# A change to a kernel

A Trainium2 kernel in raw Bass. Each change is traced through the code before it is run; then its result is given, and at the end why.

## The inputs

From the reference program:

~~~python
D_MODEL = 2048
BATCH = 1
SEQ = 512
DEPTH = 1
MEM_LEN = 256
A_HEADS = 6
A_HEAD_DIM = 128
A_KV_RANK = 256
IDX_HEADS = 16
IDX_DIM = 64
TOPK_MAX = 256
Q_BLOCK = 128
B_HEADS = 12
B_KV_HEADS = 2
B_HEAD_DIM = 64
WINDOW = 128
BAND_BLOCK = 128
C_HEADS = 4
C_HEAD_DIM = 128
NUM_BUCKETS = 32
MAX_DISTANCE = 128
EPS = 1e-6
A_WIDTH = A_HEADS * A_HEAD_DIM
B_WIDTH = B_HEADS * B_HEAD_DIM
B_KV_WIDTH = B_KV_HEADS * B_HEAD_DIM
C_WIDTH = C_HEADS * C_HEAD_DIM
N_BRANCH = 3
IN_SIZES = (A_WIDTH, A_KV_RANK, IDX_HEADS * IDX_DIM, IDX_DIM, IDX_HEADS, A_WIDTH,
            B_WIDTH, B_KV_WIDTH, B_KV_WIDTH, B_WIDTH,
            C_WIDTH, C_WIDTH,
            N_BRANCH * D_MODEL)
IN_COLS = sum(IN_SIZES)
HEAD_DIM = 64
MIX_WIDTH = D_MODEL
N_HEADS_A = (MIX_WIDTH // 2) // HEAD_DIM
N_HEADS_B = (MIX_WIDTH // 2) // HEAD_DIM
WIDTH_A = N_HEADS_A * HEAD_DIM
WIDTH_B = N_HEADS_B * HEAD_DIM
IN_WIDTH = 4 * WIDTH_A + 4 * WIDTH_B
T5_MAX_DISTANCE = 1024
GRID_W = 64
NA_ROWS = 8
def setup_inputs(seed=0):
    out = dict(first_inputs(seed))
    for name, value in second_inputs(seed + 1).items():
        if name != "x":
            out[name + "_2"] = value
    return out
def setup_inputs(seed=0):
    import zlib
    import numpy as np
    out = dict(_drawn_inputs(seed))
    spreads = {}
    factors = {'norm_g': 4.299,
     'kv_norm_g': 8.0,
     'idx_k_ln_g': 7.492,
     'idx_k_ln_b': 8.0,
     'q_norm_a': 8.0,
     'k_norm_a': 8.0,
     'q_norm_b': 8.0,
     'k_norm_b': 8.0,
     'sinks_b': 27.52,
     'mem_norm_g': 8.0,
     'q_norm_c': 8.0,
     'k_norm_c': 8.0,
     'gate_bias': 8.0,
     't5_bias_2': 7.757,
     'na_rpb_2': 6.154,
     'ln_bias_2': 2.842}
    for name, (base, spread) in spreads.items():
        noise = np.random.default_rng([zlib.crc32(name.encode()), seed]).standard_normal(out[name].shape)
        drawn = base * np.exp(spread * noise) if base else spread * noise
        out[name] = __import__('jax').numpy.asarray(drawn.astype(out[name].dtype))
    for name, factor in factors.items():
        out[name] = (out[name] * factor).astype(out[name].dtype)
    return out
~~~

## The kernel

This version passes the check below. Parts that the changes do not touch are left out, as marked.

~~~python
from contextlib import ExitStack
import numpy as np
import concourse.bass as bass
from concourse import mybir
F32 = mybir.dt.float32
F32R = mybir.dt.float32r
ACT = mybir.ActivationFunctionType
ALU = mybir.AluOpType
AX = mybir.AxisListType
P = 128
D, T, MEM = 2048, 512, 256
KT = D // P
# ... lines 13 to 28 left out
G_UP, G_WO, G_IN2, G_OUT2 = 52, 60, 68, 100
# ... lines 30 to 37 left out
CON = {}
# ... lines 39 to 43 left out
BLK_START = (0, 8, 24, 32)
# ... lines 45 to 82 left out
    for half in range(2):
# ... lines 84 to 88 left out
    for cb in range(4):
# ... lines 90 to 94 left out
def build_kernel(nc, wst, xt_in, mem_in, par_in, con_in, pos_in, tab1_in, tab2_in, rpb_in, lng_in, lnb_in, out):
# ... lines 96 to 101 left out
    o_d = nc.dram_tensor("o_d", [16, P, T], F32).ap()
    mix_d = nc.dram_tensor("mix_d", [24, P, 2 * T], F32).ap()
# ... lines 104 to 109 stand in the diff
    rows_n = nc.dram_tensor("rows_n", [HEADS_2, COPIES, ROW_2], F32)
    ctx = ExitStack()
    with ctx:
# ... lines 113 to 117 left out
        def sb_at(name, shape, at, dt=F32):
            return nc.alloc_sbuf_tensor_at(name, shape, dt, offset=at)
        def sem(name):
            return ctx.enter_context(nc.semaphore(name))
        KB = 1024
        W_AT, RA, RB, Y = region(48 * KB), region(64 * KB), region(64 * KB), region(0)
# ... lines 124 to 127 left out
        act_b = [sb_at(f"act_b{i}", [P, KT, T], RB + 32 * KB * i, F32R) for i in range(2)]
# ... lines 129 to 169 left out
        bb1 = [sb_at(f"bb1{i}", [P, 2 * ROW_B - P], RB + 24 * KB + 3 * KB * i) for i in range(2)]
# ... lines 171 to 185 stand in the diff
        ln_b = sb_at("ln_b", [P, D], RA + 40 * KB)
        w_hi_x = [sb_at("w_hi_x0", [P, CK * GC], RA + 48 * KB, F32R), sb_at("w_hi_x1", [P, CK * GC], Y, F32R)]
# ... lines 188 to 191 left out
        prob = sb_at("prob", [P, 4, T], Y + 8 * KB)
        prob_t = [sb_at(f"prob_t{i}", [P, 4, P], Y + 16 * KB + 2 * KB * i) for i in range(2)]
# ... lines 194 to 247 left out
        ident = con[:, CON["ident"][0]:CON["ident"][1]]
        ones = con[:, CON["ones"][0]:CON["ones"][1]]
        aident = con[:, CON["aident"][0]:CON["aident"][1]]
        bank = [ctx.enter_context(nc.psum_tensor(f"bank{i}", [P, 512], F32)) for i in range(8)]
# ... lines 252 to 254 left out
        chunk_used = sem("chunk_used")
        ev_act, ev_dve = sem("ev_act"), sem("ev_dve")
# ... lines 257 to 279 left out
        qsq, qssq, qcp, rq_s = sem("q_squares"), sem("q_ssq_psum"), sem("q_ssq_copied"), sem("rq_chain")
# ... lines 281 to 294 stand in the diff
        e_ready, p_ready, t_ready = sem("exp_ready"), sem("prob_ready"), sem("prob_t_psum")
        half_done = sem("first_head_done")
        va, vb = sem("max_chain"), sem("scale_chain")
        pt_act, pt_dve = sem("prob_t_act"), sem("prob_t_dve")
        pv_ready, o_ready = sem("pv_psum"), sem("o_ready")
# ... lines 300 to 306 stand in the diff
        up_psum, up_ev, up_ch, up_hi, up_lo = sem("up_psum"), sem("up_read"), sem("up_chain"), sem("up_hi"), sem("up_lo")
        xr_loaded = [sem(f"xr_loaded{i}") for i in range(2)]
        x1f_s, x1h_s, x1l_s = sem("x1_ready"), sem("x1_and_keys2_hi"), sem("x1_and_queries2_lo")
# ... lines 310 to 317 left out
        def split_hi(act, c, s, early=False):
            act.wait_ge(w_loaded[s], 8 * (c - s) - 16)
            act.wait_ge(chunk_used, c - 3 if early else c - 1)
            act.activation(w_hi[s][:], w_raw[s][:], ACT.Copy).then_inc(hi_ready, 1)
        def split_lo(dve, c, s):
            dve.wait_ge(hi_ready, c + 1)
            dve.tensor_tensor(w_lo[s][:], w_raw[s][:], w_hi[s][:].bitcast(F32), ALU.subtract).then_inc(lo_ready, 1)
        def chunk_ready(pe, c):
            pe.wait_ge(hi_ready, c + 1)
            pe.wait_ge(lo_ready, c + 1)
# ... lines 328 to 333 left out
        def rows_t(pe, s, kts, act, banks, first_k=0, last_k=KT - 1):
            for kt in kts:
                for n in range(2):
                    k = CK * s + kt
                    last = mm3(pe, bank[banks[n]][:], wt(w_hi[s], kt, n * P, P), wt(w_lo[s], kt, n * P, P),
                               act[0][:, k, :], act[1][:, k, :], start=(k == first_k), stop=(k == last_k))
            return last
# ... lines 341 to 355 left out
        def tb_of(k):
            return TB - 1 - k
# ... lines 358 to 363 left out
        def logit1(kind, k, e=0):
# ... lines 365 to 369 left out
        def unit_of(step, cc):
# ... lines 371 to 378 stand in the diff
        PARTS_2 = ((0, 4), (4, 8), (14, 15), (8, 10), (10, 14), (15, 16))
        Y_LOADS = (0, 1, 3, 4)
        def q_rows(att, dst, src):
            if att == "N2":
                return (dst.rearrange("p (b r c) -> p b r c", b=4, r=8),
# ... lines 384 to 410 stand in the diff
# ... lines 411 to 483 left out
        BIAS_JOBS = [(tab1, slice(0, 6), 0, 512, rows_1a[:, 0:512]), (tab1, slice(0, 6), 512, ROW_A, rows_1a[:, 512:ROW_A]),
# ... lines 485 to 488 left out
        def _(pe):
# ... lines 490 to 838 left out
            def qk2(kind, step, cc, par):
                u, off = unit_of(step, cc), at2(kind, cc)[1]
                (q_h, k_h), (q_l, k_l) = qkvg[par][0:2], qk_lo(kind, par)
                c, w = (tb_of(cc), 512) if kind == "A2" else (cc, 256)
                def keys(t, half):
                    if kind == "A2":
                        return t[half, :]
                    return t[half, :].rearrange("p (r c) -> p r c", c=64)[:, :, BLK_START[cc]:BLK_START[cc] + 32]
# ... lines 847 to 987 stand in the diff
# ... lines 988 to 1011 left out
            def early_products(c, kts):
# ... lines 1013 to 1031 stand in the diff
                    pe.wait_ge(o2_ready, 16)
                if n_out >= 2:
                    pe.wait_ge(ev_act, EV_ACT_OUT + n_out - 1)
                    pe.wait_ge(ev_dve, EV_DVE_OUT + n_out - 1)
                if n_out:
                    pe.wait_ge(x1_scaled, n_out)
                    for b in range(TB):
                        for n in range(4):
                            pe.matmul(bank[4 * s + b][:, n * P:(n + 1) * P], xw[s][:, n, b * P:(b + 1) * P], ident,
# ... lines 1041 to 1046 stand in the diff
                                pe.matmul(bank[4 * s + b][:, n * P:(n + 1) * P], xw[s][:, n, b * P:(b + 1) * P], aident,
# ... lines 1048 to 1074 left out
        def _(act):
            for first, n in ((e_ready, 8), (pt_act, 4), (i_rel, 6), (x1h_s, 2), (ev_act, 3)):
                act.sem_inc(first, n)
            def copy(dst, src, **kw):
                return act.activation(dst, src, ACT.Copy, **kw)
# ... lines 1080 to 1326 left out
            with act.Fori(0, 4) as i:
                for s in range(2):
# ... lines 1329 to 1331 left out
                    copy(act_b[0][:, bass.ds(4 * i + 2 * s, 2), :], stage[s][:]).then_inc(x1h_s, 1)
            def exp2(kind, step, cc):
                u, w = unit_of(step, cc), 512 if kind == "A2" else 256
                slot, off = at2(kind, cc)
                for e in range(2):
# ... lines 1337 to 1352 stand in the diff
            def y_hi(p):
# ... lines 1354 to 1392 stand in the diff
                        if cc == 1:
                            summed(g)
                            dst, src = q_rows(new, qkvg[1 - par][0][:], bank[0][:])
                            copy(dst, src)
                            dst, src = q_rows(new, q_raw[new == "N2"][:], bank[0][:])
# ... lines 1398 to 1413 left out
            with act.Fori(0, 2) as i:
                pair_step(2 * i + 10, 1, "M2", "M2", "N2")
                pair_step(2 * i + 11, 0, "M2", "M2", "N2")
# ... lines 1417 to 1430 stand in the diff
                act.wait_ge(w_loaded[c % 2], 8 * (2 * G_OUT2 + c - c % 2) - 16)
# ... lines 1432 to 1438 stand in the diff
# ... lines 1439 to 1453 left out
        def _(dve):
# ... lines 1455 to 1874 left out
            def part_lo(parts, p, before):
                k0, k1 = parts[p]
                dve.wait_ge(oh_s, before + p + 1)
                dve.tensor_tensor(act_b[1][:, k0:k1, :], o_raw[:, k0:k1, :], act_b[0][:, k0:k1, :].bitcast(F32),
                                  ALU.subtract).then_inc(olo_s, 1)
# ... lines 1880 to 1915 left out
            with dve.Fori(0, 4) as i:
                for s in range(2):
# ... lines 1918 to 1925 left out
                    dve.wait_ge(x1h_s, 2 * i + (s + 3))
                    dve.tensor_tensor(act_b[1][:, bass.ds(4 * i + 2 * s, 2), :], stage[s][:],
                                      act_b[0][:, bass.ds(4 * i + 2 * s, 2), :].bitcast(F32), ALU.subtract).then_inc(x1l_s, 1)
            def soft2_a(kind, step, cc, par):
# ... lines 1930 to 1936 stand in the diff
                        tb = tb_of(cc)
                        ins = dve.tensor_tensor_reduce(out=dst, in0=src[:], in1=b2[2 * par + e][:, 384 - P * tb:896 - P * tb],
                                                       scale=1.0, scalar=-3.4e38, op0=ALU.add, op1=ALU.max,
                                                       accum_out=mx[:, cc, e:e + 1])
                    else:
                        ins = dve.tensor_tensor_reduce(out=dst[:, off:off + 256], in0=src[:, off:off + 256],
# ... lines 1943 to 1949 left out
            def soft2_b(kind, step, cc):
                u, w = unit_of(step, cc), 512 if kind == "A2" else 256
                slot, off = at2(kind, cc)
                for e in range(2):
                    pr = prob[:, 2 * slot + e, off:off + w]
                    dve.wait_ge(e2_ready, 2 * u + (e + 1))
# ... lines 1956 to 1969 stand in the diff
                                                    in1=qkvg[par][3][:], op0=ALU.mult, op1=ALU.mult)
                else:
                    for cb in range(4):
                        ov, gv = (t[:].rearrange("p (r c) -> p r c", c=64)[:, :, 16 * cb:16 * cb + 16]
                                  for t in (o_st[par], qkvg[par][3]))
                        last = dve.scalar_tensor_tensor(
                            out=ov, in0=bank[O_BANK][:, P * cb:P * cb + P].rearrange("p (r c) -> p r c", c=16),
                            scalar=0.5, in1=gv, op0=ALU.mult, op1=ALU.mult)
                last.then_inc(o2_ready, 1)
            def last_lo(k, par, n):
# ... lines 1980 to 2035 stand in the diff
                        if cc == 1:
# ... lines 2037 to 2046 left out
                            dve.wait_ge(ev_act, evac_act(step, 0))
                            dve.tensor_tensor(q_l[:], q_raw[new == "N2"][:], q_h[:].bitcast(F32), ALU.subtract)\
                                .then_inc(x1l_s, 1)
                        elif cc == 3:
# ... lines 2051 to 2059 stand in the diff
                            dve.scalar_tensor_tensor(out=qkvg[1 - par][3][:], in0=th_2[:, par, :], scalar=1.0,
                                                     in1=bank[in2_banks(kind, cc)[1]][:], op0=ALU.add,
                                                     op1=ALU.mult).then_inc(ev_dve, 1)
# ... lines 2063 to 2074 left out
            dve.wait_ge(nb_ready, 16)
# ... lines 2076 to 2095 stand in the diff
                dve.wait_ge(hi_ready, 2 * G_OUT2 + c + 1)
# ... lines 2097 to 2103 stand in the diff
                    for c in range(13, 16):
                        last_split_lo(c)
                dve.wait_ge(chunk_used, 2 * G_OUT2 + 4 * n_out + 4)
# ... lines 2107 to 2137 left out
        def _(pool):
# ... lines 2139 to 2312 left out
            def window_bias(step, par):
                pool.wait_ge(b2_loaded[par], bias2_count(step, par))
                pool.nop(nofuse=True)
                for e in range(2):
                    for cb in range(4):
                        c0 = BLK_START[cb] - 16 * cb + 16
                        m = con[:, CON["nmask"][0] + 32 * cb:CON["nmask"][0] + 32 * cb + 32]
# ... lines 2320 to 2339 stand in the diff
                        pool.nop(nofuse=True)
                    if following == "N2" and not (isinstance(step, int) and step < 9):
                        pool.wait_ge(nb_ready, 2 * step - 16)
                        pool.nop(nofuse=True)
# ... lines 2344 to 2350 stand in the diff
            pair_step(1, 0, "A2", None, "A2")
# ... lines 2352 to 2355 left out
            pair_step(9, 0, "N2", "A2", "N2")
# ... lines 2357 to 2363 stand in the diff
# ... lines 2364 to 2425 left out
~~~

## The check

Each version is built for the chip and then run in the instruction-level simulator with its race detector on. The run must end, and the outputs must be finite and agree with the reference within bounds. A version can fail by a data race, a semaphore race, a deadlock, NaN or inf, wrong values, a read of memory that it has not written, or a refusal by the build. The simulator fills memory that was never written with NaN and refuses most reads of bytes that still belong to an earlier tile.

## Change 1, to the kernel above

~~~diff
--- before.py
+++ after.py
@@ -104,6 +104,8 @@
     x1_d = nc.dram_tensor("x1_d", [8, P, 2, T], F32).ap()
     y_d = nc.dram_tensor("y_d", [16, P, T], F32).ap()
     first_d = nc.dram_tensor("first_d", [8, 16], F32).ap()
+    flip_d = [nc.dram_tensor(f"flip_d{i}", [P, 4, 256], F32) for i in range(2)]
+    v2_d = nc.dram_tensor("v2_d", [T, P], F32)
     rows_a = nc.dram_tensor("rows_a", [HEADS_A, COPIES, ROW_A], F32)
     rows_b = nc.dram_tensor("rows_b", [ITEMS_B, COPIES, 2 * ROW_B], F32)
     rows_2d = nc.dram_tensor("rows_2d", [HEADS_2, COPIES, ROW_2], F32)
@@ -171,15 +173,17 @@
         qkvg = [[sb_at(f"qkvg{i}{c}", [P, T], RA + 2 * KB * (4 * i + c), F32R if c < 2 else F32) for c in range(4)]
                 for i in range(2)]
         qk_lo_a = [[sb_at(f"qk_lo_a{i}{c}", [P, T], Y + 2 * KB * (2 * i + c), F32R) for c in range(2)] for i in range(2)]
-        qk_lo_n = [sb_at(f"qk_lo_n{c}", [P, T], RA + 16 * KB + 2 * KB * c, F32R) for c in range(2)]
+        qk_lo_n = [[sb_at(f"qk_lo_n{i}{c}", [P, T], RA + (16, 60)[i] * KB + 2 * KB * c, F32R) for c in range(2)] for i in range(2)]
         q_raw = [sb_at(f"q_raw{i}", [P, T], RA + (24, 22)[i] * KB) for i in range(2)]
         b2 = [sb_at(f"b2_{i}", [P, 896], RA + (16, 56)[i // 2] * KB + 3584 * (i % 2)) for i in range(4)]
         nl = [sb_at(f"nl{i}", [P, 8, 64], RA + 24 * KB + 2 * KB * i) for i in range(2)]
         nb = [sb_at(f"nb{i}", [P, 4, 8, 32], (RA + 28 * KB if i < 2 else Y) + 4 * KB * (i % 2)) for i in range(4)]
-        v_tok = [sb_at(f"v_tok{i}", [P, 8, P], RA + 36 * KB + 4 * KB * i) for i in range(2)]
-        v_win = [sb_at(f"v_win{i}", [P, 1024], RA + 48 * KB + 4 * KB * i) for i in range(2)]
-        prob_t_b = [sb_at(f"prob_t_b{i}", [P, 4, P], RA + 52 * KB + 2 * KB * i) for i in range(2)]
-        prob_t_c = [sb_at(f"prob_t_c{i}", [P, 4, P], RA + 56 * KB + 2 * KB * i) for i in range(2)]
+        v_tok_a = [sb_at(f"v_tok_a{i}", [P, 4, P], RA + 36 * KB + 2 * KB * i) for i in range(2)]
+        v_tok_n = [sb_at(f"v_tok_n{i}", [P, 4, 2, P], RA + (40, 36)[i] * KB) for i in range(2)]
+        flip = sb_at("flip", [P, 4, 256], Y + 16 * KB)
+        flip_a = [flip, sb_at("flip_a1", [P, 4, 256], RA + 40 * KB)]
+        flip_n = [flip, sb_at("flip_n1", [P, 4, 256], RA + 56 * KB)]
+        prob2_t = [sb_at(f"prob2_t{i}", [P, 4, 256], RA + 48 * KB + 4 * KB * i) for i in range(2)]
         th_2 = sb_at("th_2", [P, 2, T], RA + 44 * KB)
         z = sb_at("z", [P, TB, D], RA)
         ln_g = sb_at("ln_g", [P, D], RA + 32 * KB)
@@ -281,14 +285,14 @@
         gth = sem("gate_tanh")
         mix_h = sem("mix_first_bank_read")
         it_loaded = [sem(f"item_loaded{i}") for i in range(2)]
-        iq_loaded = [sem(f"iq_loaded{i}") for i in range(2)]
+        iq_loaded = [sem(f"iq_and_prob2_t_loaded{i}") for i in range(2)]
         b_loaded = [sem(f"bias_loaded{i}") for i in range(2)]
         b2_loaded = [sem(f"bias2_loaded{i}") for i in range(2)]
         nb_ready = sem("nbias_ready")
         s2_ready, l2_ready, m2_ready = sem("logits2_psum"), sem("logits2_ready"), sem("max2_ready")
-        e2_ready, p2_ready, t2_ready = sem("exp2_ready"), sem("prob2_ready"), sem("prob2_t_psum")
+        e2_ready, p2_ready, flip_ready = sem("exp2_ready"), sem("prob2_ready"), sem("prob2_flipped")
         v2a = sem("scale2_chain")
-        pt2_act, pt2_dve = sem("prob2_t_act"), sem("prob2_t_dve")
+        flip_stored = [sem(f"prob2_flipped_stored{i}") for i in range(2)]
         pv2_ready, o2_ready = sem("pv2_psum"), sem("o2_ready")
         y_out = [sem(f"y_out{i}") for i in range(2)]
         s_ready, l_ready, m_ready = sem("logits_psum"), sem("logits_ready"), sem("max_ready")
@@ -300,7 +304,8 @@
         o_out = [sem(f"o_out{i}") for i in range(2)]
         i_psum, i_rel, i_acc = sem("idx_psum"), sem("idx_relu"), sem("idx_acc")
         topk_s, cz_s, zero_s = sem("topk_chain"), sem("causal_fill"), sem("score_zero")
-        vt_psum, vt_ready, vw_ready = sem("v_tok_psum"), sem("v_tok_ready"), sem("v_windows")
+        v2_stored, v2_loaded = sem("v2_stored"), sem("v2_loaded")
+        PROB2_T0 = 64
         ol_s = [sem(f"o_loaded{i}") for i in range(6)]
         oh_s, olo_s = sem("o_hi"), sem("o_lo")
         mg_loaded = sem("mixg_loaded")
@@ -371,8 +376,6 @@
             return 4 * step + (cc - 4)
         def evac_act(step, half):
             return 2 * step + (52 + half)
-        def turns_done(kind, step, part):
-            return step if kind == "A2" else 2 * step + (part - 9)
         def evac_dve(step, half):
             return 2 * step + (28 + half)
         PARTS_1 = ((0, 3), (3, 6), (6, 10), (10, 14), (14, 15), (15, 16))
@@ -384,27 +387,30 @@
                         src.rearrange("p (r b c) -> p b r c", b=4, r=8))
             return dst, src
         def at2(kind, cc):
-            return (cc // 2, 256 * (cc % 2)) if kind == "M2" else (cc % 2, 0)
-        def bank_pair(kind, cc):
-            return {"A2": cc % 2, "M2": cc // 2, "N2": 0}[kind]
+            return (cc % 2, 0) if kind == "A2" else (cc // 2, 256 * (cc % 2))
         def qk_lo(att, par):
-            return qk_lo_a[par] if att == "A2" else qk_lo_n
-        def logit_bank(kind, cc, e):
-            return bank[2 * bank_pair(kind, cc) + 2 + e]
-        def turn_bank(kind, cc, e):
-            return bank[T_BANK[e]] if kind == "N2" else bank[2 * bank_pair(kind, cc) + 2 + e]
-        def turned_to(kind, cc, e):
-            return ((prob_t, prob_t_c if kind == "M2" else prob_t_b)[bank_pair(kind, cc)])[e]
-        def v_turn_bank(kind, part):
-            return bank[O_BANK if kind == "M2" and part else V_BANK]
+            return (qk_lo_a if att == "A2" else qk_lo_n)[par]
+        def logit_bank(kind, step, cc, e):
+            if kind == "A2":
+                return bank[2 * (cc % 2) + 2 + e]
+            last = isinstance(step, int) and step == 16
+            return bank[(2 * (cc // 2) if last else 0) + 2 + e]
         def in2_banks(kind, cc):
-            return (0, 1) if kind or cc < 2 else (6, 7)
+            return (0, 1) if cc < 2 or kind == "A2" else (4, 5) if kind else (6, 7)
+        def flips(kind, step, cc):
+            return 32 * step + (16 * (cc // 2) - 16) if kind == "A2" else 16 * step + 128
+        WINDOW_PIECES = [(cb, w, max(32 * w - s, 0), min(32 * w + 32 - s, 32), max(s, 32 * w) % 32)
+                         for cb, s in enumerate(BLK_START) for w in range(2) if s < 32 * w + 32 and s + 32 > 32 * w]
+        def v2_loads(kind, step):
+            return 16 * step if kind == "A2" else 96 * step - 640
+        def pv2_done(step, pair):
+            return 2 * step + (pair - 1)
         def y_count(step, par):
             return 8 * step + (8 - 8 * par)
         def bias2_count(step, par):
             return 16 * step + (16 - 16 * par)
         KV_BANK = (0, 2)
-        Q_BANK, T_BANK, O_BANK, V_BANK = (2, 3), (4, 5), 6, 7
+        O_BANK = 6
         BAND0 = lambda k: 0 if tb_of(k) else P
         block = ctx.enter_context(nc.Block())
         @block.sync
@@ -847,141 +853,71 @@
                 for n, (q, k) in enumerate(((q_h, k_h), (q_l, k_h), (q_h, k_l))):
                     for e in range(2):
                         half = slice(64 * e, 64 * e + 64)
-                        ins = pe.matmul(logit_bank(kind, cc, e)[:, off:off + w], q[half, c * P:(c + 1) * P], keys(k, half),
+                        ins = pe.matmul(logit_bank(kind, step, cc, e)[:, off:off + w], q[half, c * P:(c + 1) * P], keys(k, half),
                                         start=(n == 0), stop=(n == 2))
                         if n == 2:
                             ins.then_inc(s2_ready, 1)
-            def turn2(kind, step, cc):
-                u, n = unit_of(step, cc), 4 if kind == "A2" else 2
-                slot, off = at2(kind, cc)
-                for e in range(2):
-                    pe.wait_ge(p2_ready, 2 * u + (e + 1))
-                    for b in range(n):
-                        c = slice(off + b * P, off + (b + 1) * P)
-                        last = pe.transpose(turn_bank(kind, cc, e)[:, c], prob[:, 2 * slot + e, c], ident)
-                    last.then_inc(t2_ready, 1)
             def pv2(kind, step, cc, par):
-                u, n = unit_of(step, cc), 4 if kind == "A2" else 2
-                c = tb_of(cc) if kind == "A2" else cc
-                pe.wait_ge(pt2_dve, u + 1)
-                pe.wait_ge(pt2_act, u + 1)
+                slot = at2(kind, cc)[0]
+                if kind == "A2":
+                    c, n, v = tb_of(cc), 4, v_tok_a[par][:]
+                    turned = prob2_t[slot][:].rearrange("p i (e b q) -> p e b i q", e=2, b=4)
+                else:
+                    c, n, v = cc, 2, v_tok_n[par][:, cc]
+                    turned = prob2_t[slot][:].rearrange("p i (e c b q) -> p c e b i q", e=2, c=2, b=2)[:, cc % 2]
+                pe.wait_ge(iq_loaded[slot], PROB2_T0 + flips(kind, step, cc))
                 if cc == 0:
+                    pe.wait_ge(v2_loaded, v2_loads(kind, step))
                     if not (isinstance(step, int) and step == 1):
                         pe.wait_ge(o2_ready, step - 1)
-                if cc == 0 or (cc == 2 and kind != "A2"):
-                    pe.wait_ge(vt_ready, turns_done(kind, step, 1 if kind == "M2" else cc // 2))
                 for b in range(n):
                     for e in range(2):
-                        vb = b if kind == "A2" else 2 * cc + b
                         last = pe.matmul(bank[O_BANK][64 * e:64 * e + 64, c * P:(c + 1) * P],
-                                         v_tok[par][:, vb, 64 * e:64 * e + 64], turned_to(kind, cc, e)[:, at2(kind, cc)[1] // P + b, :],
+                                         v[:, b, 64 * e:64 * e + 64], turned[:, e, b],
                                          start=(b == 0), stop=(b == n - 1), skip_group_check=True)
-                if cc == 3:
+                if cc % 2 == 1:
                     last.then_inc(pv2_ready, 1)
-            def v_turn(kind, step, par, part):
-                if part == 0 and kind == "A2":
-                    pe.wait_ge(ev_dve, evac_dve(step - 1, 1))
-                    if not (isinstance(step, int) and step == 1):
-                        pe.wait_ge(vt_ready, step - 1)
-                elif part == 0:
-                    pe.wait_ge(vw_ready, step - 8)
-                    pe.wait_ge(vt_ready, turns_done(kind, step, 0) - 1)
-                elif kind == "M2":
-                    pe.wait_ge(o2_ready, step - 1)
-                else:
-                    pe.wait_ge(vt_ready, turns_done(kind, step, 0))
-                for x in range(4):
-                    src = qkvg[par][2][:, x * P:(x + 1) * P] if kind == "A2" else \
-                        v_win[par][:, (4 * part + x) * P:(4 * part + x + 1) * P]
-                    last = pe.transpose(v_turn_bank(kind, part)[:, x * P:(x + 1) * P], src, ident)
-                last.then_inc(vt_psum, 1)
             pe.wait_ge(x1f_s, 18)
             pe.wait_ge(x1h_s, 9)
             pe.wait_ge(x1l_s, 7)
-            def all_turned(u):
-                pe.wait_ge(pt2_dve, u)
-                pe.wait_ge(pt2_act, u)
-            def beat(before, step, cc, par):
-                if cc % 2 == 0:
-                    if cc == 0:
-                        pe.wait_ge(ev_dve, evac_dve(step - 1, 0))
-                        pe.wait_ge(x1l_s, step + 8)
-                    if cc or before:
-                        all_turned(unit_of(step, cc))
-                    for c in (cc, cc + 1):
-                        qk2("A2", step, c, par)
-                    if cc:
-                        for c in (0, 1):
-                            pv2("A2", step, c, par)
-                    elif before:
-                        for c in (2, 3):
-                            pv2(before, step - 1, c, 1 - par)
-                else:
-                    for c in (cc - 1, cc):
-                        turn2("A2", step, c)
-                    if cc == 1:
-                        v_turn("A2", step, par, 0)
-            def merged_burst(before, step, half, par):
-                if half == 0:
+            def beat(kind, before, step, pair, par):
+                if pair == 0:
                     pe.wait_ge(ev_dve, evac_dve(step - 1, 0))
                     pe.wait_ge(x1l_s, step + 8)
-                    all_turned(unit_of(step, 0))
-                    for cc in range(4):
-                        qk2("M2", step, cc, par)
-                    for cc in range(4) if before == "M2" else (2, 3):
-                        pv2(before, step - 1, cc, 1 - par)
-                else:
-                    for cc in range(4):
-                        turn2("M2", step, cc)
-                    for part in range(2):
-                        v_turn("M2", step, par, part)
-            def burst(kind, before, step, cc, par):
-                if kind == "A2":
-                    beat(before, step, cc, par)
-                    return
-                if kind == "M2":
-                    if cc % 2 == 0:
-                        merged_burst(before, step, cc // 2, par)
-                    return
-                if kind:
-                    if cc == 0:
-                        pe.wait_ge(ev_act, evac_act(step - 1, 0))
-                        pe.wait_ge(ev_dve, evac_dve(step - 1, 0))
-                        all_turned(unit_of(step, 0))
+                if pair or before:
+                    pe.wait_ge(l2_ready, 2 * unit_of(step, 2 * pair))
+                for cc in (2 * pair, 2 * pair + 1):
                     qk2(kind, step, cc, par)
-                if before == "M2" and cc < 2:
-                    for c in (2 * cc, 2 * cc + 1):
-                        pv2(before, step - 1, c, 1 - par)
-                    if cc == 1:
-                        turn2(kind, step, 0)
-                        v_turn(kind, step, par, 0)
-                    return
-                if cc >= 2 and kind:
-                    pv2(kind, step, cc - 2, par)
-                elif cc < 2 and before:
-                    pv2(before, step - 1, cc + 2, 1 - par)
-                if cc >= 1 and kind:
-                    turn2(kind, step, cc - 1)
-                elif cc == 0 and before:
-                    turn2(before, step - 1, 3)
-                if kind and cc == 1:
-                    v_turn(kind, step, par, 0)
-                if kind == "N2" and cc == 2:
-                    v_turn(kind, step, par, 1)
+                if kind == "A2" and pair:
+                    for cc in range(2):
+                        pv2("A2", step, cc, par)
+                elif before == "A2" and pair == 0:
+                    for cc in range(2, 4):
+                        pv2("A2", step - 1, cc, 1 - par)
+                elif before == "M2":
+                    for cc in (2 * pair, 2 * pair + 1):
+                        pv2("M2", step - 1, cc, 1 - par)
             def pair_step(step, par, kind, before, gemm=True):
                 for cc in range(4):
-                    burst(kind, before, step, cc, par)
-                    if gemm:
-                        g = 2 * step + (G_IN2 + cc // 2)
-                        if cc % 2 == 0 and kind and (cc or before):
-                            pe.wait_ge(ev_act, g - 17)
-                            pe.wait_ge(ev_dve, g - 41)
-                        chunk_ready(pe, 2 * g + cc % 2)
-                        rows_t(pe, cc % 2, range(6), act_b, in2_banks(kind, cc))
-                        if cc == 1 and not kind:
-                            pe.wait_ge(x1h_s, 10)
-                            pe.wait_ge(x1l_s, 8)
-                        rows_t(pe, cc % 2, range(6, 8), act_b, in2_banks(kind, cc)).then_inc(chunk_used, 1)
+                    if kind and cc % 2 == 0:
+                        beat(kind, before, step, cc // 2, par)
+                    g = 2 * step + (G_IN2 + cc // 2)
+                    if cc % 2 == 0 and before:
+                        if kind == "A2" or (before == "A2" and cc == 0):
+                            pe.wait_ge(ev_act, evac_act(step, cc // 2 - 1))
+                            pe.wait_ge(ev_dve, evac_dve(step, cc // 2 - 1))
+                        elif before == "M2":
+                            pe.wait_ge(ev_act, evac_act(step - 1, cc // 2))
+                            pe.wait_ge(ev_dve, evac_dve(step - 1, cc // 2))
+                    elif cc == 2 and kind:
+                        pe.wait_ge(ev_act, evac_act(step, 0))
+                        pe.wait_ge(ev_dve, evac_dve(step, 0))
+                    chunk_ready(pe, 2 * g + cc % 2)
+                    rows_t(pe, cc % 2, range(6), act_b, in2_banks(kind, cc))
+                    if cc == 1 and not kind:
+                        pe.wait_ge(x1h_s, 10)
+                        pe.wait_ge(x1l_s, 8)
+                    rows_t(pe, cc % 2, range(6, 8), act_b, in2_banks(kind, cc)).then_inc(chunk_used, 1)
             pair_step(0, 1, None, None)
             pair_step(1, 0, "A2", None)
             with pe.Fori(0, 3) as i:
@@ -1013,19 +949,21 @@
                 if 0 in kts:
                     chunk_ready(pe, 2 * G_OUT2 + c)
                 out_products(0, 0, c, kts, (0, 1))
-            merged_burst("M2", 16, 0, 1)
+            pe.wait_ge(x1l_s, 24)
+            pe.wait_ge(ev_dve, evac_dve(15, 0))
+            pe.wait_ge(l2_ready, 2 * unit_of(16, 0))
+            for cc in range(2):
+                qk2("M2", 16, cc, 1)
+            for cc in range(2):
+                pv2("M2", 15, cc, 0)
             pe.wait_ge(ev_act, evac_act(15, 1))
             pe.wait_ge(ev_dve, evac_dve(15, 1))
+            for cc in range(2, 4):
+                qk2("M2", 16, cc, 1)
             early_products(0, range(4))
-            v_turn("N2", 16, 1, 0)
+            for cc in range(2, 4):
+                pv2("M2", 15, cc, 0)
             early_products(1, range(4))
-            for cc in range(2):
-                turn2("M2", 16, cc)
-            v_turn("N2", 16, 1, 1)
-            for cc in range(2, 4):
-                turn2("M2", 16, cc)
-            for cc in range(4):
-                pv2("M2", 16, cc, 1)
             pe.wait_ge(l2_ready, 128)
             def out_group(n_out, s):
                 if n_out == 1:
@@ -1041,6 +979,9 @@
                                       start=(n == 0), stop=False, is_transpose=True, skip_group_check=True)
                 for c in range(4):
                     if c == 2 and n_out == 0:
+                        for cc in range(4):
+                            pv2("M2", 16, cc, 1)
+                    if c == 3 and n_out == 0:
                         pe.wait_ge(xr_loaded[s], 80)
                         for b in range(TB):
                             for n in range(4):
@@ -1337,16 +1278,6 @@
                     pr = prob[:, 2 * slot + e, off:off + w]
                     act.wait_ge(m2_ready, 2 * u + (e + 1))
                     act.activation(pr, pr, ACT.Exp, bias=nmx[:, cc, e:e + 1], accum_out=rs[:, cc, e:e + 1]).then_inc(e2_ready, 1)
-            def turned2_act(kind, step, cc):
-                n = 2 if kind == "N2" else 4
-                act.wait_ge(t2_ready, 2 * unit_of(step, cc) + 2)
-                copy(turned_to(kind, cc, 1)[:, 0:n, :],
-                     turn_bank(kind, cc, 1)[:, 0:n * P].rearrange("p (a b) -> p a b", b=P))\
-                    .then_inc(pt2_act, 2 if kind == "M2" else 1)
-            def v_turned(kind, step, par, part):
-                act.wait_ge(vt_psum, turns_done(kind, step, part))
-                copy(v_tok[par][:, 4 * part:4 * part + 4, :],
-                     v_turn_bank(kind, part)[:].rearrange("p (a b) -> p a b", b=P)).then_inc(vt_ready, 1)
             def last_hi(k, par):
                 act.wait_ge(o2_ready, k + 1)
                 copy(act_b[0][:, k, :], o_st[par][:]).then_inc(oh_s, 1)
@@ -1354,39 +1285,14 @@
                 k0, k1 = PARTS_2[p]
                 act.wait_ge(y_loaded[Y_LOADS.index(p)], 32)
                 copy(act_b[0][:, k0:k1, :], o_raw[:, k0:k1, :]).then_inc(oh_s, 1)
-            def burst_act(kind, before, step, cc, par):
-                if kind == "A2":
-                    for c in (cc, cc + 1) if cc % 2 == 0 else (cc - 1, cc):
-                        (turned2_act if cc % 2 else exp2)(kind, step, c)
-                    if cc == 1:
-                        v_turned(kind, step, par, 0)
-                    return
-                if kind == "M2":
-                    if cc == 0:
-                        for c in range(4):
-                            exp2(kind, step, c)
-                    elif cc == 2:
-                        for c in (1, 3):
-                            turned2_act(kind, step, c)
-                        for part in range(2):
-                            v_turned(kind, step, par, part)
-                    return
-                if kind:
-                    exp2(kind, step, cc)
-                if cc >= 1 and kind:
-                    turned2_act(kind, step, cc - 1)
-                elif cc == 0 and before == "N2":
-                    turned2_act(before, step - 1, 3)
-                if kind and cc == 1:
-                    v_turned(kind, step, par, 0)
-                if kind == "N2" and cc == 2:
-                    v_turned(kind, step, par, 1)
             def pair_step(step, par, kind, before, new, final=False):
                 for cc in range(4):
                     g = 2 * step + (G_IN2 + cc // 2)
                     if kind:
                         split_hi(act, 2 * g + (cc % 2 + 1), 1 - cc % 2)
-                    burst_act(kind, before, step, cc, par)
+                        if cc % 2 == 0:
+                            for c in (cc, cc + 1):
+                                exp2(kind, step, c)
                     if new:
                         if not kind:
                             split_hi(act, 2 * g + (cc % 2 + 1), 1 - cc % 2)
@@ -1417,14 +1323,12 @@
             pair_step(14, 1, "M2", "M2", "N2")
             pair_step(15, 0, "M2", "M2", "N2", final=True)
             split_hi(act, 2 * G_OUT2 + 1, 1)
-            burst_act("M2", "M2", 16, 0, 1)
-            v_turned("N2", 16, 1, 0)
+            for c in range(4):
+                exp2("M2", 16, c)
             last_hi(14, 0)
             y_hi(3)
-            turned2_act("M2", 16, 1)
-            v_turned("N2", 16, 1, 1)
-            turned2_act("M2", 16, 3)
             y_hi(4)
+            split_hi(act, 2 * G_OUT2 + 2, 0)
             last_hi(15, 1)
             act.drain().then_inc(barrier, 1)
             def last_split_hi(c):
@@ -1432,7 +1336,7 @@
                 act.wait_ge(chunk_used, 2 * G_OUT2 + (12 if c == 15 else 11))
                 act.activation(last_hi_w[c - 12][:], w_raw[c % 2][:], ACT.Copy).then_inc(hi_ready, 1)
             def rows_out(n_out):
-                for c in range(1 if n_out else 2, 5):
+                for c in range(1 if n_out else 3, 5):
                     if c == 3:
                         act.wait_ge(xr_loaded[(n_out + 1) % 2], 16 * ((n_out + 1) // 2) + 80)
                         copy(xw[(n_out + 1) % 2][:], xw[(n_out + 1) % 2][:], scale=ALPHA).then_inc(x1_scaled, 1)
@@ -1930,7 +1834,7 @@
                 u = unit_of(step, cc)
                 slot, off = at2(kind, cc)
                 for e in range(2):
-                    dst, src = prob[:, 2 * slot + e, :], logit_bank(kind, cc, e)
+                    dst, src = prob[:, 2 * slot + e, :], logit_bank(kind, step, cc, e)
                     dve.wait_ge(s2_ready, 2 * u + (e + 1 if kind != "M2" else 4 if not off else 2))
                     dve.nop(nofuse=True)
                     if kind == "A2":
@@ -1956,14 +1860,23 @@
                     dve.reciprocal(rden[:, cc, e:e + 1], rs[:, cc, e:e + 1]).then_inc(v2a, 1)
                     dve.wait_ge(v2a, 2 * u + (e + 1))
                     scaled(pr, pr, rden[:, cc, e:e + 1]).then_inc(p2_ready, 1)
-            def turned2_dve(kind, step, cc):
-                n = 2 if kind == "N2" else 4
-                dve.wait_ge(t2_ready, 2 * unit_of(step, cc) + 2)
-                dve.tensor_copy(turned_to(kind, cc, 0)[:, 0:n, :],
-                                turn_bank(kind, cc, 0)[:, 0:n * P].rearrange("p (a b) -> p a b", b=P))\
-                    .then_inc(pt2_dve, 2 if kind == "M2" else 1)
+            def flip2(kind, step, cc):
+                slot = at2(kind, cc)[0]
+                if not (isinstance(step, int) and step == 1 and cc < 2):
+                    dve.wait_ge(flip_stored[slot], flips(kind, step, cc) - 16)
+                src = prob[:, 2 * slot:2 * slot + 2, :]
+                if kind == "A2":
+                    dve.wait_ge(p2_ready, 2 * unit_of(step, cc) + 2)
+                    dve.nop(nofuse=True)
+                    dve.transpose(flip_a[slot][:].rearrange("p j (e m) -> p e j m", e=2),
+                                  src.rearrange("p e (j m) -> p e j m", j=4)).then_inc(flip_ready, 1)
+                else:
+                    dve.wait_ge(p2_ready, 2 * unit_of(step, cc) + 2)
+                    dve.nop(nofuse=True)
+                    dve.transpose(flip_n[slot][:].rearrange("p j (t m) -> p t j m", t=4),
+                                  src.rearrange("p e (c j m) -> p (e c) j m", c=2, j=4)).then_inc(flip_ready, 2)
             def gated2(kind, step, par):
-                dve.wait_ge(pv2_ready, step)
+                dve.wait_ge(pv2_ready, pv2_done(step, 1))
                 dve.wait_ge(y_out[par], y_count(step, par))
                 if kind == "A2":
                     last = dve.scalar_tensor_tensor(out=o_st[par][:], in0=bank[O_BANK][:], scalar=0.5,
@@ -1980,56 +1893,29 @@
                 dve.wait_ge(oh_s, len(PARTS_1) + n)
                 dve.tensor_tensor(act_b[1][:, k, :], o_st[par][:], act_b[0][:, k, :].bitcast(F32), ALU.subtract)\
                     .then_inc(olo_s, 1)
-            def merged_dve(before, step, cc, par, split):
-                if cc == 0:
-                    dve.wait_ge(nb_ready, 2 * step - 16)
-                    for c in range(4):
-                        soft2_a("M2", step, c, par)
-                elif cc == 1:
-                    gated2(before, step - 1, 1 - par)
-                elif cc == 2:
-                    for c in (1, 3):
-                        turned2_dve("M2", step, c)
-                split()
-                if cc == 0:
-                    for c in range(4):
-                        soft2_b("M2", step, c)
-            def beat_dve(before, step, cc, par, split):
+            def beat_dve(kind, before, step, cc, par, split):
                 if cc % 2 == 0:
-                    if cc == 0:
+                    if cc == 0 and kind == "A2":
                         dve.wait_ge(b2_loaded[par], bias2_count(step, par))
+                    elif cc == 0:
+                        dve.wait_ge(nb_ready, 2 * step - 16)
                     for c in (cc, cc + 1):
-                        soft2_a("A2", step, c, par)
+                        soft2_a(kind, step, c, par)
                     split()
                     for c in (cc, cc + 1):
-                        soft2_b("A2", step, c)
+                        soft2_b(kind, step, c)
+                        if kind == "A2" or c % 2:
+                            flip2(kind, step, c)
                 else:
-                    if cc == 1 and before:
+                    if before == ("A2" if cc == 1 else "M2"):
                         gated2(before, step - 1, 1 - par)
-                    for c in (cc - 1, cc):
-                        turned2_dve("A2", step, c)
                     split()
-            def burst_dve(kind, before, step, cc, par):
-                if kind:
-                    if cc == 0:
-                        dve.wait_ge(nb_ready, 2 * step - 16)
-                    soft2_a(kind, step, cc, par)
-                if cc >= 1 and kind:
-                    turned2_dve(kind, step, cc - 1)
-                elif cc == 0 and before == "N2":
-                    turned2_dve(before, step - 1, 3)
-                if cc == 1 and before:
-                    gated2(before, step - 1, 1 - par)
-                if kind:
-                    soft2_b(kind, step, cc)
             def pair_step(step, par, kind, before, new, final=False):
                 for cc in range(4):
                     g = 2 * step + (G_IN2 + cc // 2)
                     split = lambda: split_lo(dve, 2 * g + (cc % 2 + 1), 1 - cc % 2)
-                    if kind == "M2":
-                        merged_dve(before, step, cc, par, split)
-                    elif kind:
-                        beat_dve(before, step, cc, par, split)
+                    if kind:
+                        beat_dve(kind, before, step, cc, par, split)
                     if new:
                         if not kind:
                             split()
@@ -2051,9 +1937,13 @@
                             if final:
                                 part_lo(PARTS_2, 0, len(PARTS_1))
                             summed(g)
-                            if new == "N2" and not (isinstance(step, int) and step < 10):
-                                dve.wait_ge(vw_ready, step - 9)
-                            dve.tensor_copy(qkvg[1 - par][2][:], bank[in2_banks(kind, cc)[0]][:])
+                            if not (isinstance(step, int) and step < 2):
+                                dve.wait_ge(v2_stored, 64 * step - 64)
+                                dve.nop(nofuse=True)
+                            dst, src = qkvg[1 - par][2][:], bank[in2_banks(kind, cc)[0]][:]
+                            if new == "N2":
+                                dst, src = dst.rearrange("p (w r c) -> p w r c", w=2, r=8), src.rearrange("p (r w c) -> p w r c", w=2, r=8)
+                            dve.transpose(dst, src)
                             dve.wait_ge(ev_act, evac_act(step, 1))
                             if kind == "M2":
                                 dve.wait_ge(o2_ready, step - 1)
@@ -2076,20 +1966,19 @@
             for cc in range(2):
                 soft2_a("M2", 16, cc, 1)
             split_lo(dve, 2 * G_OUT2 + 1, 1)
-            part_lo(PARTS_2, 1, len(PARTS_1))
             for cc in range(2, 4):
                 soft2_a("M2", 16, cc, 1)
-            for cc in range(2):
+            for cc in range(4):
                 soft2_b("M2", 16, cc)
+                if cc % 2:
+                    flip2("M2", 16, cc)
+            part_lo(PARTS_2, 1, len(PARTS_1))
             gated2("M2", 15, 0)
-            for cc in range(2, 4):
-                soft2_b("M2", 16, cc)
             last_lo(14, 0, 3)
-            turned2_dve("M2", 16, 1)
-            turned2_dve("M2", 16, 3)
             part_lo(PARTS_2, 3, len(PARTS_1))
+            part_lo(PARTS_2, 4, len(PARTS_1))
+            split_lo(dve, 2 * G_OUT2 + 2, 0)
             gated2("M2", 16, 1)
-            part_lo(PARTS_2, 4, len(PARTS_1))
             last_lo(15, 1, 6)
             dve.drain().then_inc(barrier, 1)
             def last_split_lo(c):
@@ -2097,7 +1986,7 @@
                 dve.tensor_tensor(last_lo_w[c - 12][:], w_raw[c % 2][:], last_hi_w[c - 12][:].bitcast(F32),
                                   ALU.subtract).then_inc(lo_ready, 1)
             def rows_out(n_out):
-                for c in range(1 if n_out else 2, 5):
+                for c in range(1 if n_out else 3, 5):
                     if 4 * n_out + c < 13:
                         split_lo(dve, 2 * G_OUT2 + 4 * n_out + c, c % 2)
                 if n_out == 2:
@@ -2320,20 +2209,52 @@
                         last = pool.tensor_tensor(nb[2 * par + e][:, cb, :, :], nl[e][:, :, c0:c0 + 32],
                                                   m.unsqueeze(1).to_broadcast([P, 8, 32]), ALU.add)
                     last.then_inc(nb_ready, 1)
-            def windows(step, par):
+            def v_to_tokens(kind, step, par):
                 pool.wait_ge(ev_dve, evac_dve(step - 1, 1))
+                if not (isinstance(step, int) and step == 1):
+                    pool.wait_ge(v2_loaded, v2_loads("A2" if isinstance(step, int) and step == 9 else kind, step - 1))
                 pool.nop(nofuse=True)
-                for cb in range(4):
-                    last = pool.tensor_copy(v_win[par][:, 256 * cb:256 * cb + 256].rearrange("p (r c) -> p r c", c=32),
-                                            qkvg[par][2][:].rearrange("p (r c) -> p r c", c=64)[:, :, BLK_START[cb]:BLK_START[cb] + 32])
-                last.then_inc(vw_ready, 1)
+                for i in range(4):
+                    pool.dma_start(bass.AP(v2_d, 32 * i, [[16 * P, 32], [P, 16], [1, 32]]),
+                                   qkvg[par][2][32 * i:32 * i + 32, :].rearrange("p (j b) -> p j b", b=32)).then_inc(v2_stored, 16)
+                pool.wait_ge(v2_stored, 64 * step)
+                if not (isinstance(step, int) and step < 3):
+                    pool.wait_ge(pv2_ready, pv2_done(step - 2, 1))
+                pool.nop(nofuse=True)
+                if kind == "A2":
+                    pool.dma_start(v_tok_a[par][:].rearrange("p a b -> p (a b)"), v2_d.ap().rearrange("(p n) f -> p (n f)", n=4)).then_inc(v2_loaded, 16)
+                else:
+                    for cb, w, c0, c1, a in WINDOW_PIECES:
+                        pool.dma_start(v_tok_n[par][4 * c0:4 * c1, cb, :, :].rearrange("p a b -> p (a b)"),
+                                       bass.AP(v2_d, 2048 * a + 1024 * w, [[2048, c1 - c0], [256, 4], [1, 256]])).then_inc(v2_loaded, 16)
+            def flip_store(kind, step, cc):
+                slot = at2(kind, cc)[0]
+                pool.wait_ge(flip_ready, unit_of(step, cc) + (1 if kind == "A2" else 2 - cc % 2))
+                pool.wait_ge(iq_loaded[slot], PROB2_T0 - 16 + flips(kind, step, cc))
+                pool.nop(nofuse=True)
+                pool.dma_start(flip_d[slot].ap(), (flip_a if kind == "A2" else flip_n)[slot][:]).then_inc(flip_stored[slot], 16)
+            def flip_load(kind, step, cc):
+                slot = at2(kind, cc)[0]
+                pool.wait_ge(flip_stored[slot], flips(kind, step, cc))
+                if kind == "A2" and not (isinstance(step, int) and step == 1 and cc < 2):
+                    pool.wait_ge(pv2_ready, pv2_done(step, cc // 2 - 1))
+                elif kind == "N2":
+                    pool.wait_ge(pv2_ready, pv2_done(8, 1) if isinstance(step, int) and step == 9 else pv2_done(step - 1, slot))
+                pool.nop(nofuse=True)
+                pool.dma_start(prob2_t[slot][:], bass.AP(flip_d[slot], 0, [[256, P], [32 * 1024, 4], [1, 256]])).then_inc(iq_loaded[slot], 16)
+            def flips_over(kind, step, pair):
+                ccs = (2 * pair, 2 * pair + 1) if kind == "A2" else (2 * pair,)
+                for cc in ccs:
+                    flip_store(kind, step, cc)
+                for cc in ccs:
+                    flip_load(kind, step, cc)
             def y_store(step, par):
                 pool.wait_ge(o2_ready, step)
                 pool.nop(nofuse=True)
                 pool.dma_start(y_d[step - 1], o_st[par][:]).then_inc(y_out[par], 16)
             def pair_step(step, par, kind, before, following):
-                if kind == "N2":
-                    windows(step, par)
+                if kind:
+                    v_to_tokens(kind, step, par)
                 if following:
                     if not (isinstance(step, int) and step < 2):
                         pool.wait_ge(l2_ready, 8 * step - 8)
@@ -2344,7 +2265,13 @@
                     bias_load(following, step + 1, 1 - par)
                     if following == "N2":
                         window_bias(step + 1, 1 - par)
-                if before:
+                if kind:
+                    flips_over(kind, step, 0)
+                if before == "A2":
+                    y_store(step - 1, 1 - par)
+                if kind:
+                    flips_over(kind, step, 1)
+                if before == "N2":
                     y_store(step - 1, 1 - par)
             pool.wait_ge(chunk_used, 2 * G_IN2)
             pair_step(0, 1, None, None, "A2")
@@ -2357,7 +2284,9 @@
             with pool.Fori(0, 3) as i:
                 pair_step(2 * i + 10, 1, "N2", "N2", "N2")
                 pair_step(2 * i + 11, 0, "N2", "N2", "N2")
-            windows(16, 1)
+            v_to_tokens("N2", 16, 1)
+            for pair in range(2):
+                flips_over("N2", 16, pair)
             pool.drain().then_inc(barrier, 1)
             for s in range(2):
                 pool.wait_ge(y_out[s], 128)
~~~

### Trace

**Step 1. Hunks in order.**
- DRAM: `flip_d[0..1]` and `v2_d` are added.
- SBUF: `qk_lo_n` is doubled (RA+16, RA+60). `v_tok_a` (36..40), `v_tok_n` (40, 36), `flip` (Y+16), `flip_a1` (40), `flip_n1` (56) and `prob2_t` (48, 52) replace `v_tok`, `v_win`, `prob_t_b` and `prob_t_c`.
- Semaphores: `flip_ready`, `flip_stored`, `v2_stored`, `v2_loaded` come in; `iq_loaded` is reused from 64. `t2_ready`, `pt2_*`, `vt_*`, `vw_ready` go.
- Helpers: `at2`, `logit_bank`, `in2_banks` and the counts.
- PE: `turn2` and `v_turn` go; `pv2`, `beat`, `pair_step` and the tail change.
- ACT: turning copies go; chunk 2's split moves before the barrier.
- DVE: `flip2`, the transpose of v, a new tail.
- Pool: `v_to_tokens`, `flip_store`, `flip_load`, reordered `y_store`.

**Step 2. Do v rows and probability rows name the same key (A2)?** The DVE transpose works in 32x32 blocks, so `flip[32a+y, j, 128e+32b+x]` = prob[query 32a+x, e, key 128j+32b+y]. The load `[[256, P], [32 * 1024, 4], [1, 256]]` puts this at partition 4y+j, i=a. For v, `qkvg[32i+y, 32t+x]` holds feature 32i+x of token 32t+y. The store writes row 16y+t. `(p n) f -> p (n f)` with n=4 gives partition 4y+j, n=b, for t=4j+b: token 128j+32b+y. They agree, and `p e b i q` gives queries 32i+q.

**Step 3. The same for windows.** The key is 64j+32b+y, so grid row 2j+b and window column y. With v in `(w r c)` order, the DRAM row is 16y+8w+r, address 2048y+1024w+128r; step 256 over j takes rows 2j and 2j+1. Pieces: starts 0, 8, 24, 32 give 1+2+2+1 = 6. For start 8: w=0 c 0..24 a=8; w=1 c 24..32 a=0. For start 24: w=0 c 0..8 a=24; w=1 c 8..32 a=0. All 32 columns are covered each time. `(e c b q)` is 2·2·2·32 = 256 and matches `t = 2e+c`.

**Step 4. Are the new DMA operands legal?** `v_tok_n[4*c0:4*c1, cb]` is [4n, 256], while its source is [n, 4, 256]. The element counts agree and partitions come from dim 0 only. The Trainium skill does not say that both sides need one shape. This stays a small build risk. The other DMAs match in shape. Pool touches no PSUM; the v transpose reads PSUM on DVE and writes SBUF in F32.

**Step 5. Counts.** `flips` A2: step 1 gives 16 and 32, step 2 gives 48 and 64, step 8 ends at 256. Windows: step 9 gives 272, step 16 gives 384. `flip_ready` adds 1 per A2 unit, 32 after step 8; step 9 pair 0 adds 2, and the store waits 32+2 = 34. `v2_loads`: 128 after step 8, 96·9−640 = 224 after step 9. `pv2_done(1,0)` = 1 and `(1,1)` = 2, against one increment at each odd cc. The 64 of `PROB2_T0` rests on loads left out. No two DMAs in flight can meet a partial wait: `v2_stored` and `v2_loaded` are waited at full totals, and `flip_stored` has one at a time.

**Step 6. Reuse in DRAM and SBUF.** Is `flip_d[slot]` overwritten while it is being loaded? `flip_store` waits `PROB2_T0 - 16 + flips`, the previous load. `flip` itself: `flip2` waits `flips - 16`. `prob2_t`: A2 waits `pv2_done(step, cc // 2 - 1)`, the previous pair; windows wait `pv2_done(step-1, slot)`, and step 9 waits for 16. `v2_d`: stores wait for step−1's loads, with the A2 formula at step 9. The v buffer: DVE at step s waits 64(s−1), the last store from the same parity.

**Step 7. Overlaps at 8 to 9.** `v_tok_n[0]` lies on `flip_a1`; Pool's own `flip_load` of step 8 waited for its last store, so its reading has ended. `v_tok_n[1]` lies on both `v_tok_a`; at step 10 the wait is `pv2_done(8, 1)`. `flip_n1` and `qk_lo_n[1]` lie on `b2[2..3]`, last read by DVE `soft2_a` at step 8 and later written by DVE. `qk_lo_n[1]` is first written in step 9, for step 10.

**Step 8. PSUM banks.** A2 logits use 2..5 and projections 0, 1 twice a step. At cc=0 PE waits for `evac(step, -1)`, which is (step−1, 1); at cc=2 for (step, 0). Step 1 has no `before`: cc=0 rests on `x1l_s`, whose DVE subtract waited for `evac_act(0, 0)`, and cc=2 takes the `elif`. Step 9 cc=2 writes 4, 5 with no evacuation wait: these held A2 logits, and `beat` pair 1 waited `l2_ready` 2·34. Steps 10..15 wait (step−1, cc//2). Window logits share 2, 3, with each pair waiting for all previous `l2_ready`. M2's DVE wait for both units of a pair keeps PE's second half off a bank being read. At 16, pair 1 goes to 4, 5 after evac(15, 1).

**Step 9. Bank 6.** `pv2` at cc=0 waits `o2_ready` step−1. In step 1, bank 6 held v of step 0; `v2_loaded` follows Pool's wait on `evac_dve(0, 1)`, after the transpose in DVE order. Each e has its own quadrants, so `start` of one leaves the other's bits.

**Step 10. Deadlock in a middle trip?** A2 step 5: Pool loads pair 0 after `pv2` (4, 1), which PE issues in `beat` 5 pair 0 from data Pool loaded in step 4. `y_store(4)` needs `gated2` at cc=1, fed by the same `pv2`. Pair 1's load needs `pv2` (5, 0), issued after pair 1's logits, which need only DVE. Window step 12: `gated2` of 11 at cc=3 needs `pv2` pair 1 of 11, issued in `beat` 12 pair 1; Pool stores y after both flips. No cycle.

**Step 11. The tail.** ACT's `split_hi(+2)` waits `chunk_used` +1, which PE gives in `out_group` c=0, before `pv2` of 16 at c=2. DVE has `split_lo(+2)` before `gated2(16)`, so that is met. Chunks 0 and 1 need the first y parts; `early_products(1)` needs `part_lo` 1, issued before `gated2(15)`. Heads 14 and 15 belong to chunk 3, after `pv2`. `oh_s` order 14, 3, 4, 15 matches the DVE order. `out_group` 1, on banks 4..7, waits `o2_ready` 16. `w_hi_x0` lies on `prob2_t`; its writer waits `chunk_used` +11 or more. DVE drains after `gated2(16)`, so the barrier covers RA+36, where `ln_g` lands. `xw`'s place is left out.

**Step 12. Removed names.** `Q_BANK`, `T_BANK`, `V_BANK` and `turns_done` go; uses in lines left out cannot be seen.

**Step 13. Weighing.** No fault was followed to its end. The riskiest new access is Pool's load of `prob2_t` and PE's read of it. `pv2_ready` in `flip_load` and `iq_loaded` in `pv2` close it. The remaining risks are a build check on the differing DMA shapes and unseen lines. The forecast is a pass.

Verdict before the run: it passes the check (chance of passing: 77 in 100).

### Result

The version passed the check. It also gave the right result on a Trainium2 chip.

## Why change 1 passed

A near version failed with a data race:

~~~text
RaceCondition: Single-core race (core 0)
WRITE(qk_lo_n1_130) without proper synchronization with prior op READ(qk_lo_n1_130) which is PE instruction #9328, but this WRITE is only synchronized with PE instructions through #9323.
Prior Instruction I-6922 :  PE Matmult out=[dt.float32@bank2_set:[[512, 128], [1, 256]]] in=[dt.float32r@qk_lo_n1_130_set+24:[[512, 64], [64, 8], [1, 32]], dt.float32r@qkvg00_117_set+256:[[512, 64], [1, 128]]] start_tensor_calc=False stop_tensor_calc=True tile_size=(64, 128) tile_position=(0, 0)  update:S[logits2_psum]++1
[cut]
~~~

From that version to this one:

~~~diff
--- before.py
+++ after.py
@@ -174,5 +174,5 @@
                 for i in range(2)]
         qk_lo_a = [[sb_at(f"qk_lo_a{i}{c}", [P, T], Y + 2 * KB * (2 * i + c), F32R) for c in range(2)] for i in range(2)]
-        qk_lo_n = [sb_at(f"qk_lo_n{c}", [P, T], RA + 16 * KB + 2 * KB * c, F32R) for c in range(2)]
+        qk_lo_n = [[sb_at(f"qk_lo_n{i}{c}", [P, T], RA + (16, 60)[i] * KB + 2 * KB * c, F32R) for c in range(2)] for i in range(2)]
         q_raw = [sb_at(f"q_raw{i}", [P, T], RA + (24, 22)[i] * KB) for i in range(2)]
         b2 = [sb_at(f"b2_{i}", [P, 896], RA + (16, 56)[i // 2] * KB + 3584 * (i % 2)) for i in range(4)]
@@ -390,5 +390,5 @@
             return (cc % 2, 0) if kind == "A2" else (cc // 2, 256 * (cc % 2))
         def qk_lo(att, par):
-            return qk_lo_a[par] if att == "A2" else qk_lo_n
+            return (qk_lo_a if att == "A2" else qk_lo_n)[par]
         def logit_bank(kind, step, cc, e):
             if kind == "A2":
~~~

The weakest place is the low half of the keys. While windows step s runs, DVE prepares queries and keys for step s+1 once the first projection pair is summed (`if cc == 1:`). In PE order the new `beat` for pair 1 comes after that projection, and it still reads step s's low halves. No wait shown holds DVE until pair 1's matmuls are done.

The near version had one `qk_lo_n` for both parities. Its message names the PE read: `qk_lo_n1` at +24 (`BLK_START[2]`), queries at +256, output in bank2, `stop_tensor_calc=True`. That is cc=2, e=0, the third product of pair 1. The write was ordered only through PE #9323, and the read is #9328. The message does not name the writer. It is likely DVE's key subtract for the next step, which stands in left-out lines beside the printed `q_l` subtract.

`qk_lo_n` now has two sets, chosen by `[par]`, so step s writes set 1−par. From step 10 on, that set was last read by pair 1 of step s−1, and DVE's `soft2_a` has already waited `s2_ready` for those matmuls; in step 9 it is first written. The rule that an overwrite must be ordered after the earlier read comes from the message. The old single buffer was served by `merged_burst`, which issued all four `qk2` calls at half 0, before the projections.

The trace in hindsight. The forecast was right, but no step closed the risk that the near version exposed. Step 7 treats `qk_lo_n[1]` only at its first write. Steps 8 and 10 follow banks and cycles, not DVE's write beside pair 1's read.

Step 7 is loose, though harmlessly so, in "`flip_n1` and `qk_lo_n[1]` lie on `b2[2..3]`". `b2[2]` spans RA+56 to 59.5 KB and `b2[3]` 59.5 to 63 KB, so `qk_lo_n[1]`, 60 to 64 KB, meets only `b2[3]`. `flip_n1`, 56 to 60 KB, does meet both.

The pass settles step 4's doubt about the differing DMA shapes, step 5's load count of 64 and step 12's removed names. Step 5 rested on left-out loads, step 11 left `xw`'s place open, and step 12 rested on left-out uses.

To carry over. When a change moves reads of an operand behind work that lets another engine prepare the next step's copy, check that the copy is held per parity or that a wait covers the last moved read.
